# A change to a kernel

A Trainium2 kernel in raw Bass. Each change is traced through the code before it is run; then its result is given, and at the end why.

## The inputs

From the reference program:

~~~python
D_MODEL = 1024
BATCH = 1
SEQ = 256
DEPTH = 2
CHUNK = 64
Q_BLOCK = 128
HEAD_DIM = 64
ROPE_DIM = HEAD_DIM // 4
ROPE_THETA = 500000.0
RMS_EPS = 1e-6
A_HEADS = D_MODEL // (2 * HEAD_DIM)
A_WIDTH = A_HEADS * HEAD_DIM
B_HEADS = D_MODEL // (4 * HEAD_DIM)
B_QK_WIDTH = B_HEADS * 2 * HEAD_DIM
B_VDIM = 2 * HEAD_DIM
B_WIDTH = B_HEADS * B_VDIM
C_WIDTH = D_MODEL // 2
CONV_W = 3
D_HEADS = D_MODEL // (2 * HEAD_DIM)
D_WIDTH = D_HEADS * HEAD_DIM
D_LEFT_CHUNKS = 8
D_BAND = (D_LEFT_CHUNKS + 1) * CHUNK
REL_CLIP = 128
X_HEADS = 4
X_HEAD_DIM = D_MODEL // X_HEADS
N_MEM = 256
D_FF = 2816
N_EVEN = (DEPTH + 1) // 2
N_ODD = DEPTH // 2
EVEN_SIZES = (A_WIDTH, A_WIDTH, A_WIDTH, A_HEADS, B_QK_WIDTH, B_QK_WIDTH, B_WIDTH)
ODD_SIZES = (C_WIDTH, C_WIDTH, C_WIDTH, D_WIDTH, D_WIDTH, D_WIDTH)
EVEN_IN = 3 * A_WIDTH + A_HEADS + 2 * B_QK_WIDTH + B_WIDTH
ODD_IN = 3 * C_WIDTH + 3 * D_WIDTH
EVEN_MIX = A_WIDTH + B_WIDTH
ODD_MIX = C_WIDTH + D_WIDTH
RET_HEADS = 4
def setup_inputs(seed=0):
    out = dict(first_inputs(seed))
    for name, value in second_inputs(seed + 1).items():
        if name != "x":
            out[name + "_2"] = value
    return out
def setup_inputs(seed=0):
    import zlib
    import numpy as np
    out = dict(_drawn_inputs(seed))
    spreads = {}
    factors = {'odd_qk_gains': 8.0,
     'x_qk_gains': 4.244,
     'gla_b_a_2': 17.194,
     'ffn_post_norm_2': 2.785,
     'ffn_pre_norm_2': 3.062,
     'gla_w_a2_2': 2.703,
     'mix_norm_2': 2.764}
    for name, (base, spread) in spreads.items():
        noise = np.random.default_rng([zlib.crc32(name.encode()), seed]).standard_normal(out[name].shape)
        drawn = base * np.exp(spread * noise) if base else spread * noise
        out[name] = jnp.asarray(drawn.astype(out[name].dtype))
    for name, factor in factors.items():
        out[name] = (out[name] * factor).astype(out[name].dtype)
    return out
~~~

## The kernel

This version passes the check below. Parts that the changes do not touch are left out, as marked.

~~~python
from collections import namedtuple
from contextlib import ExitStack
import numpy as np
import concourse.bass as bass
from concourse import mybir
F32 = mybir.dt.float32
F32R = mybir.dt.float32r
I32 = mybir.dt.int32
ALU = mybir.AluOpType
ACT = mybir.ActivationFunctionType
AX = mybir.AxisListType
P = 128
T = 256
D = 1024
KB = D // P
# ... lines 16 to 21 stand in the diff
GATE, UP, OTHER = range(3)
RING = 4
BANKS = 4
class Stages:
    pass
class Progress:
# ... lines 28 to 34 stand in the diff
        self.gen = 0
        self.fill = 0
        self.head = 0
        self.rot = 0
        self.att = 0
# ... lines 40 to 50 left out
    for name, width in ([(f"ln{l}{j}", 8) for l in range(2) for j in range(5)]
                        + [("pre0", 8), ("pre1", 8), ("mix0", 8), ("mix1", 8), ("post0", 8), ("post1", 8), ("final", 8)]
                        + [("even", 4), ("odd", 2), ("subln", 1), ("x0", 4), ("x1", 4), ("conv", 12),
                           ("ba", 4), ("fb", 1)]):
# ... lines 55 to 57 left out
def plan_stream(io):
    loads, units, outs, lin = [], [], [], {}
    slot, holder = 0, [None] * RING
    def add(name, chunks, rows, mode, src, need, frees=lambda c: OTHER, width=CW, row0=0):
        nonlocal slot
        u0, o0, halves = len(units), len(outs), width // P
        for c, (w, col) in enumerate(chunks):
            if mode == "T" and slot % 2:
                slot = (slot + 1) % RING
            for k0 in range(row0, rows, 8):
                nk = min(8, rows - k0)
                loads.append((w[k0 * P:(k0 + nk) * P, col:col + width].rearrange("(k p) n -> p k n", p=P), nk, width))
                for half in range(halves):
                    out = o0 + halves * c + half
                    first, last = k0 == row0, k0 + nk == rows
                    if last:
                        outs.append((len(units), frees(c)))
                    i = len(units)
                    units.append(Unit(len(loads) - 1, half, k0, nk, first, last, out, mode, src,
                                      need if src != "hid" else HB * need + k0 + nk, slot, holder[slot],
                                      i + 2 if mode == "T" and half == 0 else i + 1))
                    holder[slot] = units[-1].held
                    slot = (slot + 1) % RING
        lin[name] = Linear(u0, len(units), o0, len(outs))
    def cols(w, c0, n):
        return [(w, c0 + c) for c in range(0, n, CW)]
    gen, fill = 0, 0
# ... lines 85 to 89 left out
    def project(w, *parts):
        for name, c0, width in parts:
            add(name, cols(w, c0, width), KB, "T" if name in VALUES else "F", "hn", gen)
    for n in range(2):
        def fused(w):
            return [x for c in range(0, FF, CW) for x in ((w, c), (w, FF + c))]
        kv = io["x_w_kv"][n]
# ... lines 97 to 104 stand in the diff
            w, wo = io["odd_w_in"][0], io["odd_w_out"][0]
            project(w, ("dq", 1536, 512), ("dk", 2048, 512), ("dv", 2560, 512))
            add("memk1", cols(kv, 0, D), KB, "F", "mn", fill)
            project(w, ("cb", 0, 512), ("cc", 512, 512), ("ch", 1024, 512))
        add(f"memv{n}", cols(kv, D, D), KB, "T", "mn", fill)
        gen, fill = gen + 1, fill + 1
# ... lines 111 to 138 left out
def build(nc, io, out):
# ... lines 140 to 142 left out
    for _, kind in outs:
# ... lines 144 to 151 left out
    with ExitStack() as ctx:
        def sb(name, shape, dt=F32):
            return ctx.enter_context(nc.sbuf_tensor(name, shape, dt))
        def sem(name):
            return ctx.enter_context(nc.semaphore(name))
# ... lines 157 to 168 left out
        keep = sb("keep", [P, 16, T])
        prob = sb("prob", [P, 3, 2, T])
        probT = sb("probT", [P, 2, 2, T])
# ... lines 172 to 175 left out
        hidf = sb("hidf", [P, 2, T])
# ... lines 177 to 182 left out
        work = sb("work", [P, 2 * HB, T])
        ident, ones, ones64, perm_rope, perm_ret = (mats[:, i, :] for i in range(5))
        reverse = mats[:, 6, :]
# ... lines 186 to 188 left out
        wide = ctx.enter_context(nc.psum_tensor("wide", [P, 4, 512], F32))
# ... lines 190 to 194 left out
        silu_done, hid_mul, hid_hi_ready, hid_lo_ready = sem("silu_done"), sem("hid_mul"), sem("hid_hi_ready"), sem("hid_lo_ready")
        squares_added = sem("squares_added")
        squares, sums_done, std_done, normed = sem("squares"), sem("sums_done"), sem("std_done"), sem("normed")
        const_in, mats_in, mem_in, x_in = sem("const_in"), sem("mats_in"), sem("mem_in"), sem("x_in")
        dve_chain, act_chain, pool_chain = sem("dve_chain"), sem("act_chain"), sem("pool_chain")
        head_sq, head_sums, head_std, head_normed = sem("head_sq"), sem("head_sums"), sem("head_std"), sem("head_normed")
        rot_done, rot_added = sem("rot_done"), sem("rot_added")
        scores, biased, expd, probs, turned, turned_copied = (
            sem("scores"), sem("biased"), sem("expd"), sem("probs"), sem("turned"), sem("turned_copied"))
        attended, att_out = sem("attended"), sem("att_out")
# ... lines 205 to 210 stand in the diff
        ret_s, ret_p, ret_o, ret_copied = sem("ret_s"), sem("ret_p"), sem("ret_o"), sem("ret_copied")
        gla_mm, gla_dve, gla_act = sem("gla_mm"), sem("gla_dve"), sem("gla_act")
        mean_off, mean_sums, mean_act, mean_normed = sem("mean_off"), sem("mean_sums"), sem("mean_act"), sem("mean_normed")
        final_out = sem("final_out")
        inverted = sem("inverted")
        keys_sq, keys_added, keys_scaled, keys_sums, keys_std = (
            sem("keys_sq"), sem("keys_added"), sem("keys_scaled"), sem("keys_sums"), sem("keys_std"))
        query_sq, query_sums, query_std = sem("query_sq"), sem("query_sums"), sem("query_std")
        band_in, band_turned, band_masked = sem("band_in"), sem("band_turned"), sem("band_masked")
# ... lines 220 to 222 left out
        def vals(a, nb):
            return work[:, a:a + nb, :].rearrange("p b t -> p (b t)").rearrange("p (i n) -> p i n", i=2)
        dest = {"aq": 16, "ak": 20, "bq": 24, "bk": 28, "av": 32, "bv": 36,
                "dq": 16, "dk": 20, "cb": 24, "cc": 28, "ch": 32, "dv": 36,
                "rq": 16, "rk": 20, "rg": 24, "eq": 28, "ek": 32, "rv": 36, "ev": 40,
# ... lines 228 to 257 stand in the diff
                return [i for name in names for i in range(lin[name].u0, lin[name].u1)]
            def project(*names):
                s.project(span(*names))
# ... lines 261 to 266 left out
            def head(src, nb, per, gain, before=(), after=()):
                s.head_norm(c, src, nb, per, gain, before, after)
                c.head += 1
            def spread(ids, steps=11):
# ... lines 271 to 273 left out
                    lists.append(ids[taken:upto])
                    taken = upto
# ... lines 276 to 282 stand in the diff
            def mean(nb, per, gate, before=()):
                s.mean_norm(c, nb, per, gate, before)
# ... lines 285 to 294 left out
            for n in range(2):
# ... lines 296 to 299 left out
                residual(f"down{2 * n}", 0.5, f"ln{n}1")
# ... lines 301 to 308 stand in the diff
                    head(work[:, 24:32, :], 8, 64, [("even", 2)] * 4 + [("even", 3)] * 4, bv[0:2], bv[2:4] + memv[0:2])
                    rotate(work[:, 24:32, :], perm_rope, rope_c, rope_s, memv[2:4])
                    att("B", [memv[4:6], memv[6:8], [(0, 4)], half[0:1], half[1:2], half[2:3], half[3:4], [], [], [], []])
# ... lines 312 to 387 left out
        nmax = small[:, 16:22].rearrange("p (s q) -> p s q", s=3)
        rsum = small[:, 22:28].rearrange("p (s q) -> p s q", s=3)
        rinv = small[:, 28:34].rearrange("p (s q) -> p s q", s=3)
        rinv_lam = small[:, 34:36]
        key_sq, key_sum, key_rstd = work[:, 24:32, :], work[:, 32:36, :], work[:, 36:40, :]
# ... lines 393 to 400 stand in the diff
        block = ctx.enter_context(nc.Block())
        @block.sync
        def _(sp):
            sp.dma_start(gains[:, :], io["gains"]).then_inc(const_in, 16)
            sp.dma_start(x[:, :, :], io["x"].rearrange("(k p) t -> p k t", p=P)).then_inc(x_in, 16)
            for r, (src, nk, width) in enumerate(loads):
                if r == 1:
                    sp.dma_start(mats[:, :, :], io["mats"]).then_inc(mats_in, 16)
                    sp.dma_start(colc[:, :], io["cols"]).then_inc(mats_in, 16)
# ... lines 410 to 417 left out
        def _(pe):
# ... lines 419 to 483 left out
            def write_out(gain):
# ... lines 485 to 487 left out
            def ffn_up(f, n, c, gain):
                l = lin[f"up{f}"]
                for j, i in enumerate(range(l.u0, l.u1)):
                    unit(i)
                    if n is not None and j == 11:
                        pe.wait_ge(squares_added, 7 * (c.norm + 1))
# ... lines 494 to 499 stand in the diff
                    mm = nc.tensor.matmul(wide[:, b, :], m, t1[:, 2 * b:2 * b + 2, :].rearrange("p b t -> p (b t)"),
# ... lines 501 to 503 left out
            def rotate(c, src, perm, cs, sn, between):
                if c.rot == 0:
                    pe.wait_ge(head_normed, c.head)
                else:
                    pe.wait_ge(out_evac, state.evac)
                if c.mean:
                    pe.wait_ge(mean_act, 6 * c.mean)
                for n, b in enumerate((0, 2, 1, 3)):
                    pe_rot = nc.tensor.matmul(wide[:, n, :], perm, src[:, 2 * b:2 * b + 2, :].rearrange("p b t -> p (b t)"),
# ... lines 513 to 555 stand in the diff
                        pe.wait_ge(turned_copied, c.pv + n + 1)
                        if fresh and group:
# ... lines 558 to 566 stand in the diff
                    take(between[i])
            def cross_attend(c, n, xq, xo):
# ... lines 569 to 633 left out
                turn(3)
# ... lines 635 to 647 stand in the diff
                pe.wait_ge(out_evac, state.evac)
                v, taken = vals(36, 4), 0
                for h in range(5):
                    if h < 4:
                        if h < 2:
# ... lines 653 to 669 stand in the diff
                    taken = upto
            def mean_norm(c, nb, per, gate, before):
                for step in range(2):
# ... lines 673 to 678 left out
                    src = cat if step == 0 else t1
# ... lines 680 to 706 left out
            def gla_outputs(between):
# ... lines 708 to 710 left out
                for n in range(3):
                    for h in range(4):
                        if n:
                            pe.wait_ge(gla_dve, 5 + 4 * (n - 1) + h + 1)
                        p0 = 64 * (n % 2)
# ... lines 716 to 720 left out
                for b in range(8):
# ... lines 722 to 732 left out
                    if b == 3:
# ... lines 734 to 741 stand in the diff
            order(s)
        @block.scalar
        def _(act):
            s = Stages()
            state = Progress()
            def link(ins):
                state.chain += 1
                ins.then_inc(act_chain, 1)
                act.wait_ge(act_chain, state.chain)
# ... lines 751 to 767 left out
            def logs():
                nc.scalar.preload_act_table_set("natural_log_exp_and_others")
# ... lines 770 to 853 left out
            def head_norm(c, src, nb, per, gain, before, after):
                act.wait_ge(out_evac, state.evac)
                act.wait_ge(gate_step, 4)
                if c.group:
                    act.wait_ge(att_out, c.group)
                if c.head:
                    act.wait_ge(head_normed, c.head)
                nc.scalar.activation(t1[:, 0:nb, :], src, ACT.Square).then_inc(head_sq, 1)
                take(before)
                logs()
                act.wait_ge(head_sums, c.head + 1)
# ... lines 865 to 890 stand in the diff
                    if i - 2 in pv_of:
                        n = pv_of[i - 2]
# ... lines 893 to 900 stand in the diff
                        cat_split_blocks(pvs[pv_of[i - 3]][2])
                    take(between[i])
            def cross_keys(c, n):
                nc.scalar.activation(key_sq, memk_out, ACT.Square).then_inc(keys_sq, 1)
            def cross_attend(c, n, xq, xo):
# ... lines 906 to 963 left out
                copy_turned(3)
# ... lines 965 to 972 stand in the diff
                nc.scalar.activation(forget_z(2), forget_z(2), ACT.Ln, bias=1.0).then_inc(gate_step, 1)
            def mean_norm(c, nb, per, gate, before):
# ... lines 975 to 980 left out
                act.wait_ge(out_evac, state.evac)
                nc.scalar.activation(gate, gate, ACT.Silu).then_inc(mean_act, 1)
# ... lines 983 to 1014 left out
            s.setup, s.rms, s.residual, s.ffn_up, s.project, s.first_fill = setup, rms, residual, ffn_up, take, first_fill
            s.cat_split, s.head_norm, s.attend, s.forget_gates = cat_split, head_norm, attend, forget_gates
# ... lines 1017 to 1023 stand in the diff
            s = Stages()
            state = Progress()
            def link(ins):
                state.chain += 1
                ins.then_inc(dve_chain, 1)
                dve.wait_ge(dve_chain, state.chain)
# ... lines 1030 to 1179 left out
            def head_norm(c, src, nb, per, gain, before, after):
# ... lines 1181 to 1184 left out
                for b in range(nb):
                    ins = nc.vector.scalar_tensor_tensor(src[:, b, :], src[:, b, :], gain_col(gain[b]), t2[:, b, :],
# ... lines 1187 to 1189 left out
            def rotate(c, src, perm, cs, sn, between):
                if c.rot == 0:
                    dve.wait_ge(head_normed, c.head)
                else:
                    dve.wait_ge(tables_in, 16 * 3)
                    dve.wait_ge(out_evac, state.evac)
                for n, b in enumerate((0, 2, 1, 3)):
                    pair, turned_pair = src[:, 2 * b:2 * b + 2, :], t1[:, 2 * b:2 * b + 2, :]
                    dve.wait_ge(rot_done, c.rot + n + 1)
                    nc.vector.tensor_tensor(turned_pair, wide[:, n, :].rearrange("p (a t) -> p a t", a=2),
                                            sn.to_broadcast([P, 2, T]), ALU.mult)
# ... lines 1201 to 1218 stand in the diff
                        dve.wait_ge(scores, g + 1)
                        if i - 3 in pv_of:
# ... lines 1221 to 1246 stand in the diff
                        dve.wait_ge(attended, c.pv + n + 1)
                        nc.vector.tensor_copy(cat[:, b[0]:b[-1] + 1, :],
# ... lines 1249 to 1252 left out
            def cross_keys(c, n):
# ... lines 1254 to 1257 left out
                for e in range(2):
                    ins = nc.vector.tensor_scalar(k[:, :, e, :], k[:, :, e, :], x_gain[:, 2 * n + e:2 * n + e + 1], None, ALU.mult)
                ins.then_inc(keys_scaled, 1)
            def cross_attend(c, n, xq, xo):
                def bias(h):
# ... lines 1263 to 1310 left out
            def forget_gates(c):
                dve.wait_ge(out_evac, state.evac)
                z, a, e, f = (forget_z(i) for i in range(4))
# ... lines 1314 to 1332 stand in the diff
                dve.wait_ge(out_evac, state.evac)
                for b in range(4):
                    link(nc.vector.tensor_tensor(ch[:, b, :], cc[:, b, :], ch[:, b, :], ALU.mult))
# ... lines 1336 to 1342 left out
            def retention(between):
                taken = 0
                for h in range(5):
                    if h < 4:
# ... lines 1347 to 1354 stand in the diff
                    upto = next_of(between, taken, h, 5)
# ... lines 1356 to 1414 left out
            def gla_outputs(between):
                for n in range(3):
                    for h in range(4):
                        dve.wait_ge(gla_mm, 4 + 4 * n + h)
                        if n == 0:
                            ins = nc.vector.tensor_copy(g_state[:, 0, h, :], wide[:, h, 0:T])
                        else:
                            dve.wait_ge(gla_dve, 5 + 4 * (n - 1) + h + 1)
                            ins = nc.vector.scalar_tensor_tensor(g_state[:, n, h, :], g_state[:, n - 1, h, :],
                                                                 g_decay[:, 4 * h + n:4 * h + n + 1], wide[:, h, 0:T],
                                                                 ALU.mult, ALU.add)
                        ins.then_inc(gla_dve, 1)
# ... lines 1427 to 1432 left out
            s.setup, s.rms, s.residual, s.ffn_up, s.project, s.first_fill = setup, rms, residual, ffn_up, take, first_fill
# ... lines 1434 to 1440 stand in the diff
        def _(pool):
            s = Stages()
            def add_squares(i):
                for k in range(1, 8):
# ... lines 1445 to 1447 left out
                    nc.gpsimd.tensor_tensor(t1[:, 0, :], t1[:, 0, :], t1[:, k, :], ALU.add).then_inc(squares_added, 1)
            def setup():
# ... lines 1450 to 1457 stand in the diff
            def first_fill(gain):
                add_squares(0)
            def ffn_up(f, n, c, gain):
                if f == 1:
                    pool.wait_ge(mn_lo_ready, 8 * c.fill)
                    pool.dma_start(keep[:, 0:8, :], io["mem"].rearrange("(k p) t -> p k t", p=P)).then_inc(mem_in, 16)
                if n is not None:
                    add_squares(c.norm)
            def residual(c, name, scale, gain):
# ... lines 1467 to 1473 stand in the diff
                        pool.dma_start(band(h), skew).then_inc(band_in, 16)
# ... lines 1475 to 1481 stand in the diff
                pool.wait_ge(pool_chain, 2)
                nc.gpsimd.memset(carry.rearrange("p h t -> p (h t)").rearrange("p (c j) -> p c j", j=64)[:, :, 0:1], 0.0)\
# ... lines 1484 to 1490 stand in the diff
PI = float(np.float32(np.pi))
TWO_PI = 2.0 * float(np.pi)
TWO_PI_PARTS = (6.28125, 1014 * 2.0 ** -19, TWO_PI - 6.28125 - 1014 * 2.0 ** -19)
ROUND = 1.5 * 2.0 ** 23
def constants():
# ... lines 1496 to 1517 left out
    off = f32(-1e30)
# ... lines 1519 to 1530 stand in the diff
    rot = np.stack([np.cos(ret), np.sin(ret), np.cos(dil), np.sin(dil)], axis=1).astype(f32)
    return {"mats": mats, "cols": cols, "masks": np.ascontiguousarray(masks), "decay": decay, "rotations": rot}
# ... lines 1533 to 1540 left out
        return np.concatenate([v, v], axis=-1).T
# ... lines 1542 to 1556 left out
    band = np.concatenate([np.repeat(rel[:, 0:1], 127, axis=1), rel, np.repeat(rel[:, 256:257], 128, axis=1)], axis=1)
# ... lines 1558 to 1571 left out
    io = {k[3:]: nc.dram_tensor(k, a.shape, mybir.dt.from_np(a.dtype), kind="ExternalInput").ap() for k, a in arrays.items()}
# ... lines 1573 to 1576 left out
~~~

## The check

Each version is built for the chip and then run in the instruction-level simulator with its race detector on. The run must end, and the outputs must be finite and agree with the reference within bounds. A version can fail by a data race, a semaphore race, a deadlock, NaN or inf, wrong values, a read of memory that it has not written, or a refusal by the build. The simulator fills memory that was never written with NaN and refuses most reads of bytes that still belong to an earlier tile. The race detector takes semaphore waits and drains, with what follows from them, as order. Queue order serves between TensorE's matmuls and transposes, except in the row-tile case below; on another engine it does not order a compute instruction's write after an earlier compute instruction's read, whatever the distance. It also counts as data races, when nothing orders them, two engines on one PSUM bank and 32-partition quadrant, reads included; two matmuls from different row tiles of one tiling mode into one bank and quadrant; and two Pool instructions in which different Q7 cores both read or both write the same 16 partitions, the cores being counted from each operand's start partition. A wait on an engine's compute instruction covers its earlier compute instructions. Most reads of SBUF or PSUM bytes last written under another tensor's name are refused, padding included.

## Change 1, to the kernel above

~~~diff
--- before.py
+++ after.py
@@ -16,6 +16,7 @@
 FF = 2816
 HB = FF // P
 CW = 256
+TRI = 3 * P
 EPS = 1e-6
 MEM_NORMS = 2
 LAMBDA_INIT = 0.8 - 0.6 * float(np.exp(-0.0))
@@ -28,7 +29,6 @@
     def __init__(self):
         self.split = self.evac = self.chain = 0
         self.sums = self.at = None
-        self.scaled = 0
 class Counts:
     def __init__(self):
         self.norm = 0
@@ -97,8 +97,8 @@
         ffn(2 * n, fused(io["ffn1_w_in"][n]), io["ffn1_w_out"][n])
         if n == 0:
             w, wo = io["even_w_in"][0], io["even_w_out"][0]
+            add("af", [(w, 1536)], KB, "F", "hn", gen, width=P)
             project(w, ("aq", 0, 512), ("ak", 512, 512), ("av", 1024, 512))
-            add("af", [(w, 1536)], KB, "F", "hn", gen, width=P)
             add("memk0", cols(kv, 0, D), KB, "F", "mn", fill)
             project(w, ("bq", 1544, 512), ("bk", 2056, 512), ("bv", 2568, 512))
         else:
@@ -205,6 +205,7 @@
         masks_in, pos_in, lam_in, wa_in, tables_in = (
             sem("masks_in"), sem("pos_in"), sem("lam_in"), sem("wa_in"), sem("tables_in"))
         gate_step = sem("gate_step")
+        gates_spread, gates_masked, gates_plain = sem("gates_spread"), sem("gates_masked"), sem("gates_plain")
         rope_step = sem("rope_step")
         lam_step = sem("lam_step")
         conv_done = sem("conv_done")
@@ -228,30 +229,41 @@
                 "gq": 16, "gk": 20, "gr": 24, "gv": 32,
                 "memk0": 0, "memk1": 0, "memv0": 8, "memv1": 8, "xq0": 16, "xq1": 16}
         nblk = {n: (lin[n].o1 - lin[n].o0) for n in dest}
-        causal, chunked = keep[:, 8:10, :], keep[:, 10:12, :]
+        def flat(a):
+            return a.rearrange("p q t -> p (q t)")
+        def lower(a):
+            return flat(a)[:, 0:TRI]
+        triangle, chunked = keep[:, 8, 0:P], lower(keep[:, 10:12, :])
         rope_c, rope_s = keep[:, 12:13, :], keep[:, 13:14, :]
-        dil_bias = work[:, 4:6, :]
-        chunked_odd = work[:, 40:42, :]
+        dil_bias, chunked_odd = lower(work[:, 4:6, :]), lower(work[:, 40:42, :])
         ret_c, ret_sn = work[:, 0:1, :], work[:, 1:2, :]
         dil_c, dil_sn = work[:, 2:3, :], work[:, 3:4, :]
-        decay = keep[:, 8:16, :].rearrange("p (h k) t -> p h k t", h=4)
+        decay = keep[:, 8:16, :].rearrange("p (h k) t -> p h (k t)", h=4)[:, :, 0:TRI]
         def band(h):
             return work[:, 8 + 2 * h:10 + 2 * h, :] if h < 4 else keep[:, 8 + 2 * (h - 4):10 + 2 * (h - 4), :]
-        cum, ncum = keep[0:8, 14, :], keep[0:8, 15, :]
+        ncum = keep[0:8, 15, :]
+        def gate_bias(h):
+            if h < 5:
+                return flat(work[:, 8:16, :])[:, TRI * h:TRI * h + TRI]
+            return flat(keep[:, 4:8, :])[:, TRI * (h - 5):TRI * (h - 4)] if h < 7 else lower(hidf)
+        def slot_prob(g):
+            return lower(prob[:, g % 3, :, :])
+        def slot_turned(n):
+            return lower(probT[:, n % 2, :, :])
         def half(a, h):
             return work[64 * (h % 2):64 * (h % 2) + 64, a + h // 2, :]
         def attention(kind):
             def halves(v, b0):
                 return [(h, [(v[:, :, 64 * h:64 * h + 64], 0, 64 * (h % 2))], [b0 + h // 2] if h % 2 else []) for h in range(8)]
             if kind == "A":
-                return ([([half(16, h)], [half(20, h)], causal, h, None) for h in range(8)], halves(vals(32, 4), 0), 0.125)
+                return ([(half(16, h), half(20, h), gate_bias(h), None) for h in range(8)], halves(vals(32, 4), 0), 0.125)
             if kind == "B":
                 v = vals(36, 4)
-                return ([([half(24, i)], [half(28, i)], chunked, None, i - 1 if i % 2 else None) for i in range(8)],
+                return ([(half(24, i), half(28, i), chunked, i - 1 if i % 2 else None) for i in range(8)],
                         [(2 * h + 1, [(v[:, :, P * h:P * h + P], 0, 0)], [4 + h]) for h in range(4)], 0.125)
             if kind == "D":
-                return ([([half(16, h)], [half(20, h)], band(h), None, None) for h in range(8)], halves(vals(36, 4), 4), 0.125)
-            return ([([half(28, h)], [half(32, h)], dil_bias, None, None) for h in range(8)], halves(vals(40, 4), 4), 0.125)
+                return ([(half(16, h), half(20, h), lower(band(h)), None) for h in range(8)], halves(vals(36, 4), 4), 0.125)
+            return ([(half(28, h), half(32, h), dil_bias, None) for h in range(8)], halves(vals(40, 4), 4), 0.125)
         def order(s):
             c = Counts()
             def span(*names):
@@ -276,7 +288,7 @@
                 return lists
             def att(kind, between, final=False):
                 items, pvs, scale = attention(kind)
-                s.attend(c, items, pvs, scale, between, final)
+                s.attend(c, kind, items, pvs, scale, between, final)
                 c.att += len(items)
                 c.pv += len(pvs)
                 c.group += sum(1 for _, _, out in pvs if out)
@@ -301,8 +313,13 @@
                 rms("x")
                 memk = span(f"memk{n}")
                 if n == 0:
-                    project("aq", "ak", "av", "af")
+                    project("af")
                     s.forget_gates(c)
+                    project("aq")
+                    s.forget_sums(c)
+                    project("ak")
+                    s.gate_biases(c)
+                    project("av")
                     head(work[:, 16:24, :], 8, 64, ["even"] * 4 + [("even", 1)] * 4, memk[0:2], memk[2:5])
                     att("A", spread(memk[5:8] + span("bq", "bk")))
                     bv, memv, half = span("bv"), span("memv0"), span("mixout0a")
@@ -393,8 +410,6 @@
         query_rstd = small[:, 50:58].rearrange("p (h q) -> p h q", h=4)
         x_gain = small[:, 58:62]
         lam_sum, lam_exp, neg_lam = small[:, 40:42], small[:, 42:44], small[:, 44:45]
-        def scale_by_act(items):
-            return items[0][2] is chunked or items[0][2] is dil_bias
         fills = {"hn": (hn_hi, hn_lo, hn_hi_ready, hn_lo_ready), "mn": (mn_hi, mn_lo, mn_hi_ready, mn_lo_ready)}
         def forget_z(i):
             return t2[0:8, 2 + i, :]
@@ -494,6 +509,7 @@
                         nc.tensor.matmul(wide[:, 1, 0:T], ones, t1[:, 0, :], start=True, stop=True).then_inc(sums_done, 1)
             def head_norm(c, src, nb, per, gain, before, after):
                 take(before)
+                pe.wait_ge(gates_masked, 8)
                 pe.wait_ge(head_sq, c.head + 1)
                 m = ones64 if per == 64 else ones
                 for b in range(nb // 2):
@@ -513,43 +529,32 @@
                                               start=True, stop=True)
                     pe_rot.then_inc(rot_done, 1)
                 take(between)
-            def attend(c, items, pvs, scale, between, final):
+            def attend(c, kind, items, pvs, scale, between, final):
                 pv_of = {it: n for n, (it, _, _) in enumerate(pvs)}
                 pe.wait_ge(head_std, c.head)
                 pe.wait_ge(head_normed, c.head)
-                rotated = scale_by_act(items)
+                rotated = kind in "BE"
                 if c.mean:
                     pe.wait_ge(mean_act, 6 * c.mean)
-                if items[0][3] is not None:
-                    pe.wait_ge(gate_step, 4)
                 group, fresh = c.group, True
                 for i in range(len(items) + 3):
                     if i < len(items):
-                        q, k, bias, gate, _ = items[i]
+                        q, k, _, _ = items[i]
                         if rotated and i in (0, 2):
                             pe.wait_ge(rot_added, c.rot - 2 + i)
                         if i >= 2:
                             pe.wait_ge(biased, c.att + i - 1)
-                        for t in range(2):
-                            o = wide[:, i % 2, T * t:T * t + T]
-                            for e in range(len(q)):
-                                mm = nc.tensor.matmul(o, q[e][:, P * t:P * t + P], k[e],
-                                                      start=e == 0, stop=e == len(q) - 1 and gate is None)
-                            if gate is not None:
-                                row = ident[0:8, gate:gate + 1]
-                                nc.tensor.matmul(o, cum[:, P * t:P * t + P], row.to_broadcast([8, T]), start=False, stop=False)
-                                mm = nc.tensor.matmul(o, row.to_broadcast([8, P]), ncum, start=False, stop=True)
+                        nc.tensor.matmul(wide[:, i % 2, 0:P], q[:, 0:P], k[:, 0:P], start=True, stop=True)
+                        mm = nc.tensor.matmul(wide[:, i % 2, P:TRI], q[:, P:T], k, start=True, stop=True)
                         mm.then_inc(scores, 1)
                     if i - 2 in pv_of:
                         n = pv_of[i - 2]
                         pe.wait_ge(probs, c.att + i - 1)
                         if c.pv + n:
                             pe.wait_ge(turned_copied, c.pv + n)
-                        p = prob[:, (c.att + i - 2) % 3]
-                        for kt in range(2):
-                            for qt in range(2):
-                                mm = nc.tensor.transpose(wide[:, 2, T * kt + P * qt:T * kt + P * qt + P],
-                                                         p[:, qt, P * kt:P * kt + P], ident)
+                        p = slot_prob(c.att + i - 2)
+                        for b in range(3):
+                            mm = nc.tensor.transpose(wide[:, 2, P * b:P * b + P], p[:, P * b:P * b + P], ident)
                         mm.then_inc(turned, 1)
                     if i - 3 in pv_of:
                         n = pv_of[i - 3]
@@ -558,9 +563,9 @@
                             pe.wait_ge(att_out, group)
                         for v, e, p0 in pvs[n][1]:
                             m = v.shape[2]
-                            for kt in range(2):
-                                mm = nc.tensor.matmul(wide[p0:p0 + m, 3, T * e:T * e + T], v[:, kt, :], probT[:, n % 2, kt, :],
-                                                      start=kt == 0, stop=kt == 1)
+                            o = wide[p0:p0 + m, 3, T * e:T * e + T]
+                            nc.tensor.matmul(o, v[:, 0, :], slot_turned(n)[:, 0:T], start=True, stop=False)
+                            mm = nc.tensor.matmul(o[:, P:T], v[:, 1, :], slot_turned(n)[:, T:TRI], start=False, stop=True)
                         mm.then_inc(attended, 1)
                         fresh = bool(pvs[n][2])
                         group += fresh
@@ -635,13 +640,18 @@
                 take(xo[3:4])
                 weigh(3)
                 take(xo[4:8])
+            def gate_biases(c):
+                pe.wait_ge(gate_step, 4)
+                for h in range(8):
+                    nc.tensor.matmul(wide[:, h // 2, T * (h % 2):T * (h % 2) + T], ident[0:8, h:h + 1].to_broadcast([8, P]), ncum,
+                                     start=True, stop=True).then_inc(gates_spread, 1)
             def band_bias(c):
                 pe.wait_ge(band_in, 16 * 9)
                 pe.wait_ge(head_std, c.head)
                 for h in range(8):
                     if h >= 4:
                         pe.wait_ge(band_masked, h - 3)
-                    nc.tensor.matmul(wide[:, h % 4, :], reverse, band(h).rearrange("p q k -> p (q k)"), start=True, stop=True)\
+                    nc.tensor.matmul(wide[:, h % 4, 0:TRI], reverse, lower(band(h)), start=True, stop=True)\
                         .then_inc(band_turned, 1)
                 pe.wait_ge(band_masked, 8)
             def retention(between):
@@ -653,17 +663,18 @@
                             pe.wait_ge(rot_added, 6 + 2 * h)
                         if h >= 2:
                             pe.wait_ge(ret_p, h - 1)
-                        for kt in range(2):
-                            mm = nc.tensor.matmul(wide[:, h % 2, T * kt:T * kt + T], work[:, 20 + h, P * kt:P * kt + P],
-                                                  work[:, 16 + h, :], start=True, stop=True)
+                        nc.tensor.matmul(wide[:, h % 2, 0:T], work[:, 20 + h, 0:P], work[:, 16 + h, :], start=True, stop=True)
+                        mm = nc.tensor.matmul(wide[:, h % 2, T:TRI], work[:, 20 + h, P:T], work[:, 16 + h, P:T],
+                                              start=True, stop=True)
                         mm.then_inc(ret_s, 1)
                     if h:
                         pe.wait_ge(ret_p, h)
                         if h >= 3:
                             pe.wait_ge(ret_copied, h - 2)
-                        for kt in range(2):
-                            mm = nc.tensor.matmul(wide[:, 2 + h % 2, 0:T], v[:, kt, P * (h - 1):P * h], probT[:, (h - 1) % 2, kt, :],
-                                                  start=kt == 0, stop=kt == 1)
+                        p = slot_turned(h - 1)
+                        nc.tensor.matmul(wide[:, 2 + h % 2, 0:T], v[:, 0, P * (h - 1):P * h], p[:, 0:T], start=True, stop=False)
+                        mm = nc.tensor.matmul(wide[:, 2 + h % 2, P:T], v[:, 1, P * (h - 1):P * h], p[:, T:TRI],
+                                              start=False, stop=True)
                         mm.then_inc(ret_o, 1)
                     upto = next_of(between, taken, h, 5)
                     take(between[taken:upto])
@@ -734,8 +745,8 @@
                         take(between[3:4])
             s.setup, s.rms, s.residual, s.ffn_up, s.project, s.write_out = setup, rms, residual, ffn_up, take, write_out
             s.band_bias, s.conv = band_bias, take
-            s.first_fill = s.cat_split = s.forget_gates = s.cross_keys = lambda *a: None
-            s.cross_attend = cross_attend
+            s.first_fill = s.cat_split = s.forget_gates = s.forget_sums = s.cross_keys = lambda *a: None
+            s.cross_attend, s.gate_biases = cross_attend, gate_biases
             s.head_norm, s.rotate, s.attend = head_norm, rotate, attend
             s.retention, s.mean_norm = retention, mean_norm
             s.gla_gates, s.gla_scores, s.gla_outputs = gla_gates, gla_scores, gla_outputs
@@ -865,26 +876,17 @@
                 o, i = t2[:, 0:nb, :].rearrange("p (b a) t -> p b (a t)", a=2), wide[:, 0:nb // 2, :]
                 rsqrt(o, 1.0 / per, i, o).then_inc(head_std, 1)
                 take(after)
-            def attend(c, items, pvs, scale, between, final):
+            def attend(c, kind, items, pvs, scale, between, final):
                 pv_of, group = {it: n for n, (it, _, _) in enumerate(pvs)}, c.group
-                by_act = scale_by_act(items)
                 state.at = c
                 if final:
                     act.wait_ge(unit_done, last_reader["mn", c.fill - 1] + 1)
                 for i in range(len(items) + 3):
-                    if by_act and 1 <= i <= len(items) and items[i - 1][4] is None:
-                        g = c.att + i - 1
-                        state.scaled += 1
-                        act.wait_ge(inverted, state.scaled)
-                        for qt in range(2):
-                            p = prob[:, g % 3, qt, :]
-                            e = nc.scalar.activation(p, p, ACT.Copy, scale=rinv[:, g % 3, qt:qt + 1])
-                        e.then_inc(probs, 1)
                     if i < len(items):
                         g = c.att + i
                         act.wait_ge(biased, g + 1)
                         for qt in range(2):
-                            p = prob[:, g % 3, qt, :]
+                            p = slot_prob(g)[:, P * qt:TRI if qt else P]
                             e = nc.scalar.activation(p, p, ACT.Exp, bias=nmax[:, g % 3, qt:qt + 1],
                                                      accum_out=rsum[:, g % 3, qt:qt + 1])
                         e.then_inc(expd, 1)
@@ -893,8 +895,7 @@
                         act.wait_ge(turned, c.pv + n + 1)
                         if n >= 2:
                             act.wait_ge(attended, c.pv + n - 1)
-                        nc.scalar.activation(probT[:, n % 2, :, :], wide[:, 2, :].rearrange("p (k q) -> p k q", k=2),
-                                             ACT.Copy).then_inc(turned_copied, 1)
+                        nc.scalar.activation(slot_turned(n), wide[:, 2, 0:TRI], ACT.Copy).then_inc(turned_copied, 1)
                     if final and i - 3 in pv_of and pvs[pv_of[i - 3]][2]:
                         group += 1
                         act.wait_ge(att_out, group)
@@ -965,8 +966,12 @@
                 take(xo[3:4])
                 high_out(3)
                 take(xo[4:8])
+            def gate_biases(c):
+                for h in range(8):
+                    act.wait_ge(gates_spread, h + 1)
+                    nc.scalar.activation(gate_bias(h)[:, P:2 * P], wide[:, h // 2, T * (h % 2):T * (h % 2) + P], ACT.Copy)\
+                        .then_inc(gates_plain, 1)
             def forget_gates(c):
-                logs()
                 act.wait_ge(gate_step, 1)
                 nc.scalar.activation(forget_z(2), forget_z(1), ACT.Exp, scale=-1.0).then_inc(gate_step, 1)
                 act.wait_ge(gate_step, 2)
@@ -1017,7 +1022,8 @@
             s.cross_keys, s.cross_attend = cross_keys, cross_attend
             s.mean_norm, s.gla_gates, s.gla_scores, s.rotate = mean_norm, gla_gates, gla_scores, rotate
             s.retention = s.conv = s.gla_outputs = take
-            s.band_bias = s.write_out = lambda *a: None
+            s.band_bias = s.write_out = s.forget_sums = lambda *a: None
+            s.gate_biases = gate_biases
             order(s)
         @block.vector
         def _(dve):
@@ -1201,18 +1207,16 @@
                     link(nc.vector.tensor_tensor(pair, pair, cs.to_broadcast([P, 2, T]), ALU.mult))
                     nc.vector.tensor_tensor(pair, pair, turned_pair, ALU.add).then_inc(rot_added, 1)
                 take(between)
-            def attend(c, items, pvs, scale, between, final):
+            def attend(c, kind, items, pvs, scale, between, final):
                 pv_of = {it: n for n, (it, _, _) in enumerate(pvs)}
-                by_act = scale_by_act(items)
                 state.at = c
                 dve.wait_ge(masks_in, 32)
-                if c.head == 4:
+                if kind == "A":
+                    dve.wait_ge(gates_plain, 8)
+                    dve.wait_ge(gates_masked, 8)
+                if kind == "D":
                     dve.wait_ge(band_masked, 8)
                 for i in range(len(items) + 3):
-                    if by_act and 1 <= i <= len(items) and items[i - 1][4] is None:
-                        g = c.att + i - 1
-                        dve.wait_ge(expd, g + 1)
-                        nc.vector.reciprocal(rinv[:, g % 3, :], rsum[:, g % 3, :]).then_inc(inverted, 1)
                     if i < len(items):
                         g = c.att + i
                         bias = items[i][2]
@@ -1221,26 +1225,29 @@
                             dve.wait_ge(turned, c.pv + pv_of[i - 3] + 1)
                         if i >= 2:
                             dve.wait_ge(probs, g - 1)
-                        src = wide[:, i % 2, :].rearrange("p (q k) -> p q k", q=2)
-                        link(nc.vector.scalar_tensor_tensor(prob[:, g % 3, :, :], src, scale, bias, ALU.mult, ALU.add))
-                        nc.vector.tensor_reduce(nmax[:, g % 3, :], prob[:, g % 3, :, :], AX.X, ALU.max, negate=True)\
+                        p = slot_prob(g)
+                        link(nc.vector.scalar_tensor_tensor(p, wide[:, i % 2, 0:TRI], scale, bias, ALU.mult, ALU.add))
+                        nc.vector.tensor_reduce(nmax[:, g % 3, 0:1], p[:, 0:P], AX.X, ALU.max, negate=True)
+                        nc.vector.tensor_reduce(nmax[:, g % 3, 1:2], p[:, P:TRI], AX.X, ALU.max, negate=True)\
                             .then_inc(biased, 1)
-                    if 1 <= i <= len(items) and not (by_act and items[i - 1][4] is None):
+                    if 1 <= i <= len(items):
                         g = c.att + i - 1
-                        partner = items[i - 1][4]
+                        partner = items[i - 1][3]
                         dve.wait_ge(expd, g + 1)
                         link(nc.vector.reciprocal(rinv[:, g % 3, :], rsum[:, g % 3, :]))
-                        p = prob[:, g % 3, :, :]
+                        p = slot_prob(g)
                         if partner is None:
-                            nc.vector.tensor_tensor(p, p, rinv[:, g % 3, :].unsqueeze(2).to_broadcast([P, 2, T]), ALU.mult)\
+                            nc.vector.tensor_scalar(p[:, 0:P], p[:, 0:P], rinv[:, g % 3, 0:1], None, ALU.mult)
+                            nc.vector.tensor_scalar(p[:, P:TRI], p[:, P:TRI], rinv[:, g % 3, 1:2], None, ALU.mult)\
                                 .then_inc(probs, 1)
                         else:
                             link(nc.vector.tensor_scalar(rinv_lam, rinv[:, g % 3, :], neg_lam, None, ALU.mult))
                             dve.wait_ge(probs, g)
-                            for qt in range(2):
-                                ins = nc.vector.scalar_tensor_tensor(p[:, qt, :], p[:, qt, :], rinv_lam[:, qt:qt + 1],
-                                                                     prob[:, (g - 1) % 3, qt, :], ALU.mult, ALU.add)
-                            ins.then_inc(probs, 1)
+                            first = slot_prob(g - 1)
+                            nc.vector.scalar_tensor_tensor(p[:, 0:P], p[:, 0:P], rinv_lam[:, 0:1], first[:, 0:P],
+                                                           ALU.mult, ALU.add)
+                            nc.vector.scalar_tensor_tensor(p[:, P:TRI], p[:, P:TRI], rinv_lam[:, 1:2], first[:, P:TRI],
+                                                           ALU.mult, ALU.add).then_inc(probs, 1)
                     if i - 3 in pv_of and pvs[pv_of[i - 3]][2]:
                         n = pv_of[i - 3]
                         b = pvs[n][2]
@@ -1314,19 +1321,27 @@
                 link(nc.vector.tensor_scalar(z, z, gain_col("fb")[0:8], None, ALU.add))
                 link(nc.vector.tensor_scalar(a, z, -1.0, None, ALU.mult))
                 nc.vector.tensor_tensor(a, a, z, ALU.max).then_inc(gate_step, 1)
+            def forget_sums(c):
+                z, a, e, f = (forget_z(i) for i in range(4))
                 dve.wait_ge(gate_step, 3)
                 link(nc.vector.scalar_tensor_tensor(f, z, 0.0, e, ALU.min, ALU.subtract))
                 link(nc.vector.memset(a, 1.0))
                 link(nc.vector.tensor_tensor_scan(z, a, f, 0.0, ALU.mult, ALU.add))
-                nc.vector.tensor_scalar(cum, z, 8.0, None, ALU.mult)
-                nc.vector.tensor_scalar(ncum, z, -8.0, None, ALU.mult).then_inc(gate_step, 1)
+                nc.vector.tensor_scalar(ncum, z, -1.0, None, ALU.mult).then_inc(gate_step, 1)
+            def gate_biases(c):
+                dve.wait_ge(masks_in, 32)
+                for h in range(8):
+                    dve.wait_ge(gates_spread, h + 1)
+                    nc.vector.tensor_tensor(gate_bias(h).rearrange("p (b k) -> p b k", b=3)[:, 0::2, :],
+                                            wide[:, h // 2, T * (h % 2):T * (h % 2) + T].rearrange("p (b k) -> p b k", b=2),
+                                            triangle.unsqueeze(1).to_broadcast([P, 2, P]), ALU.add).then_inc(gates_masked, 1)
             def band_bias(c):
                 for h in range(8):
                     dve.wait_ge(band_turned, h + 1)
-                    for qt in range(2):
-                        ins = nc.vector.tensor_tensor(band(h)[:, qt, :], wide[:, h % 4, T * (1 - qt):T * (1 - qt) + T],
-                                                      chunked_odd[:, qt, :], ALU.add)
-                    ins.then_inc(band_masked, 1)
+                    bias = lower(band(h))
+                    nc.vector.tensor_tensor(bias[:, 0:P], wide[:, h % 4, T:TRI], chunked_odd[:, 0:P], ALU.add)
+                    nc.vector.tensor_tensor(bias[:, P:TRI], wide[:, h % 4, 0:T], chunked_odd[:, P:TRI], ALU.add)\
+                        .then_inc(band_masked, 1)
             def conv(ids):
                 cb, cc, ch, y = work[:, 24:28, :], work[:, 28:32, :], work[:, 32:36, :], t1[:, 0:4, :]
                 w = gains[:, GC["conv"]:GC["conv"] + 12]
@@ -1347,8 +1362,8 @@
                         dve.wait_ge(ret_s, h + 1)
                         if h >= 2:
                             dve.wait_ge(ret_o, h - 1)
-                        nc.vector.tensor_tensor(probT[:, h % 2, :, :], wide[:, h % 2, :].rearrange("p (k q) -> p k q", k=2),
-                                                decay[:, h, :, :], ALU.mult).then_inc(ret_p, 1)
+                        nc.vector.tensor_tensor(slot_turned(h), wide[:, h % 2, 0:TRI], decay[:, h, :], ALU.mult)\
+                            .then_inc(ret_p, 1)
                     if h:
                         dve.wait_ge(ret_o, h)
                         nc.vector.tensor_copy(cat[:, h - 1, :], wide[:, 2 + h % 2, 0:T]).then_inc(ret_copied, 1)
@@ -1434,7 +1449,7 @@
             s.cat_split, s.head_norm, s.attend, s.forget_gates, s.write_out = cat_split, head_norm, attend, forget_gates, write_out
             s.rotate, s.conv, s.retention, s.mean_norm = rotate, conv, retention, mean_norm
             s.gla_gates, s.gla_scores, s.gla_outputs = gla_gates, gla_scores, gla_outputs
-            s.band_bias = band_bias
+            s.band_bias, s.forget_sums, s.gate_biases = band_bias, forget_sums, gate_biases
             s.cross_keys, s.cross_attend = cross_keys, cross_attend
             order(s)
         @block.gpsimd
@@ -1450,8 +1465,8 @@
                 pool.dma_start(prob[:, 0, 0, :], io["lam"].partition_broadcast(P)).then_inc(lam_in, 16)
                 pool.dma_start(pos[:, :], io["positions"].partition_broadcast(P)).then_inc(pos_in, 16)
                 pool.dma_start(keep[:, 0:8, :], io["mem"].rearrange("(k p) t -> p k t", p=P)).then_inc(mem_in, 16)
-                pool.dma_start(causal, io["masks"][:, 0:2, :]).then_inc(masks_in, 16)
-                pool.dma_start(chunked, io["masks"][:, 2:4, :]).then_inc(masks_in, 16)
+                pool.dma_start(keep[:, 8:10, :], io["masks"][:, 0:2, :]).then_inc(masks_in, 16)
+                pool.dma_start(keep[:, 10:12, :], io["masks"][:, 2:4, :]).then_inc(masks_in, 16)
                 nc.gpsimd.memset(wa2[96:128, :], 0.0).then_inc(pool_chain, 1)
                 pool.wait_ge(pool_chain, 1)
                 pool.dma_start(wa2[112:128, :], io["wa2"]).then_inc(wa_in, 16)
@@ -1467,7 +1482,7 @@
                 add_squares(c.norm)
                 if name == "down2":
                     pool.wait_ge(unit_done, lin[name].u1)
-                    pool.dma_start(chunked_odd, io["masks"][:, 2:4, :]).then_inc(band_in, 16)
+                    pool.dma_start(work[:, 40:42, :], io["masks"][:, 2:4, :]).then_inc(band_in, 16)
                     for h in range(8):
                         b = io["band"]
                         skew = bass.AP(b.tensor, 512 * h, [[1, P], [P, 2], [1, T]])
@@ -1475,7 +1490,7 @@
                 if name == "down4":
                     pool.wait_ge(unit_done, lin[name].u1)
                     pool.dma_start(work[:, 0:4, :], io["rotations"]).then_inc(tables_in, 16)
-                    pool.dma_start(dil_bias, io["masks"][:, 4:6, :]).then_inc(tables_in, 16)
+                    pool.dma_start(work[:, 4:6, :], io["masks"][:, 4:6, :]).then_inc(tables_in, 16)
                     pool.dma_start(keep[:, 8:16, :], io["decay"]).then_inc(tables_in, 16)
             def gla_gates(between):
                 nc.gpsimd.memset(carry, 1.0).then_inc(pool_chain, 1)
@@ -1484,7 +1499,7 @@
                     .then_inc(pool_chain, 1)
                 nc.gpsimd.memset(g_scores, 0.0).then_inc(pool_chain, 1)
             s.setup, s.first_fill, s.ffn_up, s.residual, s.gla_gates = setup, first_fill, ffn_up, residual, gla_gates
-            s.cross_keys = s.cross_attend = lambda *a: None
+            s.cross_keys = s.cross_attend = s.forget_sums = s.gate_biases = lambda *a: None
             s.rms = s.project = s.head_norm = s.attend = s.mean_norm = s.cat_split = s.rotate = lambda *a: None
             s.forget_gates = s.band_bias = s.conv = s.retention = s.gla_scores = s.gla_outputs = s.write_out = lambda *a: None
             order(s)
@@ -1519,12 +1534,15 @@
     count = ((q >= k) & (q - k <= 128)) * 1.0 + ((q >= k) & ((q - k) % 4 == 0)) + ((q >= k) & ((q - k) % 16 == 0))
     kinds = [np.where(q >= k, f32(0), off), np.where(q // 64 >= k // 64, f32(0), off),
              np.where(count > 0, np.log(np.maximum(count, 1.0)), off)]
-    masks = np.concatenate([m.astype(f32).reshape(2, P, T).transpose(1, 0, 2) for m in kinds], axis=1)
+    masks = np.zeros((P, 6, T), f32)
+    for i, m in enumerate(kinds):
+        masks[:, 2 * i:2 * i + 2].reshape(P, 2 * T)[:, 0:TRI] = np.concatenate([m[0:P, 0:P], m[P:T, 0:P], m[P:T, P:T]], axis=1)
     decay = np.zeros((P, 8, T), f32)
     for h in range(4):
         g = 1.0 - 2.0 ** (-5.0 - h)
         d = np.where(k >= q, g ** np.maximum(k - q, 0), 0.0) * P ** -0.5
-        decay[:, 2 * h:2 * h + 2] = d.reshape(2, P, T).transpose(1, 0, 2)
+        decay[:, 2 * h] = d[0:P]
+        decay[:, 2 * h + 1, 0:P] = d[P:T, P:T]
     freq = f32(10000.0) ** (-np.linspace(0.0, 1.0, 64, dtype=f32))
     ret = t.astype(f32)[None, :] * freq[p % 64][:, None]
     dil = t.astype(f32)[None, :] * cols[:, 1:2]
~~~

### Trace

1. Hunks in order.
- `TRI = 3 * P` = 384; `state.scaled` is dropped.
- `af` is added before `aq`, `ak`, `av`, which changes stream order and ring slots.
- New semaphores are `gates_spread`, `gates_masked` and `gates_plain`.
- New views are `flat`, `lower`, `gate_bias`, `slot_prob` and `slot_turned`. `decay` becomes 384 wide. `cum` is gone. Items become 4-tuples.
- `order` interleaves `forget_sums` and `gate_biases` with the projections.
- PE: `head_norm` waits `gates_masked`. Attend issues two score matmuls, three transposes and two PV matmuls. `gate_biases` is new on `wide` banks 0 to 3. `band_bias` and `retention` use 384 columns.
- ACT: probability scaling is removed, the Exp ranges are triangular, and `gate_biases` copies are new. `logs()` leaves `forget_gates`.
- DVE: reduces and scalings are split in two, `forget_sums` is split off, and `gate_biases` adds are new.
- Pool: DMA destinations are spelled out. Host masks and decay are repacked.

2. Triangular packing. Masks are `concatenate([m[0:P, 0:P], m[P:T, 0:P], m[P:T, P:T]])`, that is [q0k0 | q1k0 | q1k1]. PE writes `wide[:, i % 2, 0:P]` from `q[:, 0:P], k[:, 0:P]` (q0k0) and `P:TRI` from `q[:, P:T], k` (q1k0, q1k1). These match. The dropped block q0k1 is masked in every kind: causal and dilated need q >= k, and chunked has q//64 at most 1 against k//64 at least 2. Band rows use the chunked mask too.

3. Transposes and PV. Block b goes to `wide[:, 2, P * b:...]`, giving [k0q0 | k0q1 | k1q1]. PV takes `slot_turned(n)[:, 0:T]` with v block 0 over all 256 queries, `start=True`. It then takes `T:TRI` with v block 1 into `o[:, P:T]`, `start=False`. The has_written bits of columns 128 to 255 were set by the first matmul, so the second accumulates there. With e = 0 in every printed item this is sound.

4. Retention. The first matmul puts k0 against all q in columns 0:256, and the second puts k1 against q1 in 256:384. The host has `decay[:, 2*h] = d[0:P]` and `decay[:, 2*h+1, 0:P] = d[P:T, P:T]`, so the flat first 384 columns agree. The two outputs match `slot_turned`.

5. Band bias. The reversed rows used to swap halves: q0 read columns 256:512 and q1 read 0:256. Now `wide[:, h % 4, T:TRI]` feeds q0k0 and `0:T` feeds q1. PE turns `lower(band(h))`, columns 0:384 of the flat pair, which covers both.

6. Softmax arithmetic without `cum`. The former gate terms were cum over q and ncum over k, times 8 times 0.125. The q term is constant along each softmax row and cancels. `ncum = -z`, added after the scale, gives the k term. Values should agree.

7. Semaphore counts of the gates. `gate_step` goes 1 (DVE max), 2 (ACT Exp), 3 (ACT Ln), 4 (DVE ncum). PE's `gate_biases` waits for 4. PE issues 8 `gates_spread`, ACT 8 `gates_plain` and DVE 8 `gates_masked`. DVE meets `forget_sums` after the `aq` take and `gate_biases` after the `ak` take, the same order as PE and ACT. No cycle shows. The later waits for 8 are met once and remain met.

8. Storage of the biases. Five heads take 5 * 384 = 1920 of 2048 columns in `work[:, 8:16]`. Heads 5 and 6 take 768 of 1024 in `keep[:, 4:8]`, and head 7 takes 384 of 512 in `hidf`. `dest` gives `memv0` block 8, but `memv` spans are taken only after att A. `memk0` occupies 0 to 7. The reload of `keep[:, 0:8]` at `f == 1` follows Pool's `add_squares` in the residuals after this attention, which depend on its results. The first memory fill that reads `keep[:, 0:8]` is in left-out lines.

9. Removed ACT scaling. `inverted` has no printed waiter or increment left. For each item DVE now supplies `probs` itself, one per g, so the waits `probs, g - 1` and `c.att + i - 1` keep their counts. The partner path waits `probs, g`, which the previous DVE item raised. The two reduces write separate columns, and `biased` rides on the second, which covers the first.

10. Operand legality in `gate_biases`. The lhsT is `ident[0:8, h:h+1].to_broadcast([8, P])`, K = 8, M = 128. The rhs `keep[0:8, 15, :]` starts on the same partition 0. DVE has one PSUM input, one SBUF input and an SBUF output. The view `b=3`, `[:, 0::2, :]` selects blocks 0 and 2, shape [128, 2, 128], and the broadcast triangle has the same shape. `lower(hidf)` rearranges the tensor itself, and nothing printed refuses that.

11. Who touches which bank in `gate_biases`? `wide` is [P, 4, 512] fp32, so each index is one 2 KiB bank. PE writes `wide[:, h // 2, T * (h % 2):...]`. Head 0 is bank 0 columns 0:256, head 1 is bank 0 columns 256:512, head 2 is bank 1, and head 7 is bank 3 upper half. Inside the loop PE has no wait at all.

12. Run h = 0. PE finishes head 0 and `gates_spread` = 1. ACT waits `gates_spread, h + 1` = 1 and reads bank 0 columns 0:128. PE meanwhile goes straight on to head 1, writing bank 0 columns 256:512 over the same partitions. Does anything order them? ACT's wait covers head 0 only, and PE waits for neither `gates_plain` nor `gates_masked`. Disjoint columns do not help: the Trainium skill's PSUM page says a different address in the same bank and quadrant still collides.

13. Do ACT and DVE exclude each other? DVE also waits only `gates_spread, h + 1`, and reads all 256 columns of head h from bank `h // 2`. ACT reads the first 128 of those same columns. Neither waits for the other's semaphore before its read. The `gates_plain` wait in DVE stands only in `attend`. For h = 3, both are released by `gates_spread` = 4 onto bank 1. For h = 7, both are released by 8 onto bank 3, even with PE finished. Read against read across two engines is included in the same PSUM rule, and the check counts it. The pair is unordered on every schedule.

14. Could an earlier failure come first? The scores of att A reuse banks 0 and 1 only after PE's `head_norm` waits `gates_masked, 8`. That does not cover ACT's copies directly, but it comes later anyway. The projections and rms before `gate_biases` keep their printed waits. The moved `af` has width P, so one half per chunk, and the planner recomputes slots, rounding T units up to even. No build refusal or deadlock was found.

15. Weighing. The triangle algebra, counts and storage hold on the printed lines. The bank sharing in `gate_biases` is certain and is met first, in layer 0: ACT and DVE read one bank with no order, and PE writes the odd head while the even head is read. The forecast is a data race through a PSUM bank conflict. A small remaining risk is a builder objection to a view such as `lower(hidf)`.

Verdict before the run: it fails with a data race (chance of passing: 4 in 100).

### Result

The version failed with a data race.

~~~text
PsumBankConflict: PSUM bank conflict (core 0): Activation READ(wide) and the earlier PE WRITE(wide) both use PSUM bank 4, partitions 0-31, and nothing orders them: the earlier instruction is PE instruction #1807 and engine Activation is only synchronized with PE instructions through #1806.
Prior Instruction I-2941 :  PE Matmult out=[dt.float32@wide_set+256:[[2048, 128], [1, 256]]] in=[dt.float32@keep_set+3840:[[4096, 8], [1, 256]], dt.float32@mats_set+1:[[896, 8], [0, 128]]] start_tensor_calc=True stop_tensor_calc=True tile_size=(32, 128) tile_position=(0, 0)  update:S[gates_spread]++1
Current Instruction I-22515 : ACT Activation wait:S[gates_spread]>=1 out=[dt.float32@work_set+2176:[[11264, 128], [1, 128]]] in=[dt.float32@wide_set:[[2048, 128], [1, 128]], 0, 1, 0] func=ActivationFunctionType.Copy  update:S[gates_plain]++1
~~~

## Trying a fix

Steps 12 and 13 found it. The message's PSUM bank 4 is `wide` bank 0: PE #1807 writes head 1 at `wide_set+256`, while ACT's first copy, waiting only for `gates_spread` 1, is ordered through #1806. Step 13's ACT and DVE reads need order too.

~~~diff
--- before.py
+++ after.py
@@ -644,5 +644,7 @@
                 pe.wait_ge(gate_step, 4)
                 for h in range(8):
-                    nc.tensor.matmul(wide[:, h // 2, T * (h % 2):T * (h % 2) + T], ident[0:8, h:h + 1].to_broadcast([8, P]), ncum,
+                    if h >= 4:
+                        pe.wait_ge(gates_plain, h - 3)
+                    nc.tensor.matmul(wide[:, h % 4, 0:T], ident[0:8, h:h + 1].to_broadcast([8, P]), ncum,
                                      start=True, stop=True).then_inc(gates_spread, 1)
             def band_bias(c):
@@ -969,6 +971,6 @@
             def gate_biases(c):
                 for h in range(8):
-                    act.wait_ge(gates_spread, h + 1)
-                    nc.scalar.activation(gate_bias(h)[:, P:2 * P], wide[:, h // 2, T * (h % 2):T * (h % 2) + P], ACT.Copy)\
+                    act.wait_ge(gates_masked, h + 1)
+                    nc.scalar.activation(gate_bias(h)[:, P:2 * P], wide[:, h % 4, 0:P], ACT.Copy)\
                         .then_inc(gates_plain, 1)
             def forget_gates(c):
@@ -1334,5 +1336,5 @@
                     dve.wait_ge(gates_spread, h + 1)
                     nc.vector.tensor_tensor(gate_bias(h).rearrange("p (b k) -> p b k", b=3)[:, 0::2, :],
-                                            wide[:, h // 2, T * (h % 2):T * (h % 2) + T].rearrange("p (b k) -> p b k", b=2),
+                                            wide[:, h % 4, 0:T].rearrange("p (b k) -> p b k", b=2),
                                             triangle.unsqueeze(1).to_broadcast([P, 2, P]), ALU.add).then_inc(gates_masked, 1)
             def band_bias(c):
~~~

Each head gets bank `h % 4`. PE writes it, DVE reads after `gates_spread`, ACT after `gates_masked`, and PE reuses it for head 4 onward after `gates_plain` reaches `h - 3`, which also covers DVE. Each semaphore still reaches 8 and the waits form no cycle. `head_sq` covers the ACT copies before the next stage. The remaining risk is a hidden fault in storage of `keep[:, 4:8]`, `hidf` or `work`, whose earlier users are partly left out. Chance of passing: 80 in 100.

The patched version passed the check.

The pass confirms the bank layout and waits in the simulator, though the patched version was not run on a chip. The patch cures the fault: every reuse of a bank follows both reads. It gives up ACT and DVE working on one head together, which the bank rule forbids, and PE running through all eight heads without a wait. The run did not test the three hunks separately.

## Why change 1 failed

The deciding rule is in the check and on the Trainium skill's PSUM page: two engines may not touch one bank and 32-partition quadrant together, reads included, even in disjoint columns. Before the change PE added the gate terms itself, in the score banks of `attend`. DVE alone read those banks, after `scores`, and PE waited for `biased` before reusing one. On a chip an overlap raises `PSUM_COLLISION` and can corrupt the reads; the chip was not run.

The trace in hindsight. The forecast before the first run was right, and step 12 decided it. Step 13 named a second fault, ACT against DVE on one bank. The message does not show it, but the code supports it, and the patched version orders that pair as well. Step 8 left the first memory fill to left-out lines, and step 14 did not work out the planner's new slots. The pass of the patched version, which keeps those lines and `lower(hidf)`, settles both doubts and the builder doubt for the check.

To carry over. When a new loop places two matmul outputs in one PSUM bank and signals after each, check that every read is ordered with every write of that bank (the reader waits for the bank's last write, or the next write waits for the read), and that two reading engines are ordered with each other, whatever columns they touch, unless they keep to different 32-partition quadrants.
